# First adaLN modulation and the first input projection reworked into two halves of the model dimension

A Trainium2 kernel in raw Bass, reviewed for correctness before it was run.

## The reference

~~~python
import math
import jax, jax.numpy as jnp
from jax import lax
import numpy as np
D_MODEL = 1024
BATCH = 1
SEQ = 512
DEPTH = 1
CHUNK = 64
EPS = 1e-6
NEG = -1e30
SWA_HEADS = 8
SWA_KV_HEADS = 2
SWA_HEAD_DIM = 64
SWA_WINDOW = 128
SWA_WINDOW_CHUNKS = SWA_WINDOW // CHUNK
MLA_HEADS = 8
MLA_Q_RANK = 256
MLA_KV_RANK = 128
MLA_NOPE_DIM = 64
MLA_ROPE_DIM = 32
MLA_V_DIM = 64
MLA_Q_BLOCK = 128
ROPE_THETA = 10000.0
SWA_Q_COLS = SWA_HEADS * SWA_HEAD_DIM
SWA_KV_COLS = SWA_KV_HEADS * SWA_HEAD_DIM
IN_COLS = SWA_Q_COLS + 2 * SWA_KV_COLS + MLA_Q_RANK + MLA_KV_RANK + MLA_ROPE_DIM
D_MIX = SWA_HEADS * SWA_HEAD_DIM + MLA_HEADS * MLA_V_DIM
PEER_HEADS = 8
PEER_N_KEYS = 128
PEER_N_EXPERTS = PEER_N_KEYS * PEER_N_KEYS
PEER_KEY_DIM = 128
PEER_TOPK = 16
PEER_TOKEN_BLOCK = 128
kernel_name = "hybrid_swa_mla_peer_adaln_block"
def rms_norm(x, g):
    xf = x.astype(jnp.float32)
    y = xf * lax.rsqrt(jnp.mean(xf * xf, axis=-1, keepdims=True) + EPS)
    return (y * g.astype(jnp.float32)).astype(x.dtype)
def rope(x, positions):
    d = x.shape[-1]
    freqs = ROPE_THETA ** (-jnp.arange(0, d, 2, dtype=jnp.float32) / d)
    ang = positions.astype(jnp.float32)[..., None] * freqs
    cos = jnp.cos(ang)[:, :, None, :]
    sin = jnp.sin(ang)[:, :, None, :]
    xf = x.astype(jnp.float32)
    x1, x2 = xf[..., : d // 2], xf[..., d // 2:]
    return jnp.concatenate([x1 * cos - x2 * sin, x1 * sin + x2 * cos], axis=-1).astype(x.dtype)
def alibi_slopes(n_heads):
    return jnp.exp2(-8.0 * jnp.arange(1, n_heads + 1, dtype=jnp.float32) / n_heads)
def swa_mixer(q, k, v, positions, q_norm, k_norm, sinks):
    B, S = q.shape[0], q.shape[1]
    NC = S // CHUNK
    G = SWA_HEADS // SWA_KV_HEADS
    W = SWA_WINDOW_CHUNKS
    q = rms_norm(q, q_norm).astype(jnp.float32) * (SWA_HEAD_DIM ** -0.5)
    k = rms_norm(k, k_norm).astype(jnp.float32)
    qc = q.reshape(B, NC, CHUNK, SWA_KV_HEADS, G, SWA_HEAD_DIM)
    def band(t):
        tc = t.reshape((B, NC, CHUNK) + t.shape[2:])
        pad = [(0, 0), (W - 1, 0)] + [(0, 0)] * (tc.ndim - 2)
        tp = jnp.pad(tc, pad)
        return jnp.concatenate([tp[:, j:j + NC] for j in range(W)], axis=2)
    kb = band(k)
    vb = band(v.astype(jnp.float32))
    pb = band(positions)
    scores = jnp.einsum('bcqkgd,bcskd->bckgqs', qc, kb)
    pq = positions.reshape(B, NC, CHUNK)
    dist = jnp.abs(pq[..., :, None] - pb[..., None, :]).astype(jnp.float32)
    slopes = alibi_slopes(SWA_HEADS).reshape(SWA_KV_HEADS, G)
    scores = scores - slopes[None, None, :, :, None, None] * dist[:, :, None, None]
    key_chunk = jnp.arange(NC)[:, None] - (W - 1) + jnp.arange(W * CHUNK)[None, :] // CHUNK
    valid = key_chunk >= 0
    scores = jnp.where(valid[None, :, None, None, None, :], scores, NEG)
    sink = sinks.astype(jnp.float32).reshape(SWA_KV_HEADS, G)[None, None, :, :, None, None]
    m = jnp.maximum(jnp.max(scores, axis=-1, keepdims=True), sink)
    p = jnp.exp(scores - m)
    denom = jnp.sum(p, axis=-1, keepdims=True) + jnp.exp(sink - m)
    o = jnp.einsum('bckgqs,bcskd->bcqkgd', p / denom, vb)
    return o.reshape(B, S, SWA_HEADS * SWA_HEAD_DIM)
def mla_mixer(c_q, c_kv, k_rope, positions, q_a_norm, kv_a_norm, w_uq, w_ukv, q_norm, k_norm):
    B, S = c_q.shape[0], c_q.shape[1]
    H = MLA_HEADS
    q = (rms_norm(c_q, q_a_norm) @ w_uq).reshape(B, S, H, MLA_NOPE_DIM + MLA_ROPE_DIM)
    q = jnp.concatenate([q[..., :MLA_NOPE_DIM], rope(q[..., MLA_NOPE_DIM:], positions)], axis=-1)
    kv = (rms_norm(c_kv, kv_a_norm) @ w_ukv).reshape(B, S, H, MLA_NOPE_DIM + MLA_V_DIM)
    k_nope, v = kv[..., :MLA_NOPE_DIM], kv[..., MLA_NOPE_DIM:]
    kr = rope(k_rope[:, :, None, :], positions)
    k = jnp.concatenate([k_nope, jnp.broadcast_to(kr, (B, S, H, MLA_ROPE_DIM))], axis=-1)
    q = rms_norm(q, q_norm).astype(jnp.float32) * ((MLA_NOPE_DIM + MLA_ROPE_DIM) ** -0.5)
    k = rms_norm(k, k_norm).astype(jnp.float32)
    v = v.astype(jnp.float32)
    outs = []
    for i in range(S // MLA_Q_BLOCK):
        start, end = i * MLA_Q_BLOCK, (i + 1) * MLA_Q_BLOCK
        s = jnp.einsum('bqhd,bkhd->bhqk', q[:, start:end], k[:, :end])
        q_chunk = (start + jnp.arange(MLA_Q_BLOCK)) // CHUNK
        k_chunk = jnp.arange(end) // CHUNK
        s = jnp.where(k_chunk[None, :] <= q_chunk[:, None], s, NEG)
        p = jax.nn.softmax(s, axis=-1)
        outs.append(jnp.einsum('bhqk,bkhd->bqhd', p, v[:, :end]))
    return jnp.concatenate(outs, axis=1).reshape(B, S, H * MLA_V_DIM)
def peer_ffn(h, w_query, sub_keys, u_table, v_table):
    B, S, D = h.shape
    T = B * S
    K = PEER_TOPK
    xt = h.reshape(T, D)
    q = (xt @ w_query).reshape(T, PEER_HEADS, 2, PEER_KEY_DIM // 2).astype(jnp.float32)
    s = jnp.einsum('thpd,hpnd->thpn', q, sub_keys.astype(jnp.float32))
    s_top, i_top = lax.top_k(s, K)
    cand = (s_top[:, :, 0, :, None] + s_top[:, :, 1, None, :]).reshape(T, PEER_HEADS, K * K)
    best, bi = lax.top_k(cand, K)
    ia, ib = bi // K, bi % K
    e = (jnp.take_along_axis(i_top[:, :, 0], ia, axis=-1) * PEER_N_KEYS
         + jnp.take_along_axis(i_top[:, :, 1], ib, axis=-1))
    g = jax.nn.softmax(best, axis=-1).astype(h.dtype)
    def block_fn(args):
        xb, eb, gb = args
        a = jax.nn.gelu(jnp.einsum('tkd,td->tk', u_table[eb], xb), approximate=False)
        return jnp.einsum('tk,tkd->td', gb * a, v_table[eb])
    nb = T // PEER_TOKEN_BLOCK
    y = lax.map(block_fn, (xt.reshape(nb, PEER_TOKEN_BLOCK, D),
                           e.reshape(nb, PEER_TOKEN_BLOCK, PEER_HEADS * K),
                           g.reshape(nb, PEER_TOKEN_BLOCK, PEER_HEADS * K)))
    return y.reshape(B, S, D)
def hybrid_layer(x, c, positions, w_ada, b_ada, norm1_g, norm2_g, w_in,
                 swa_q_norm, swa_k_norm, swa_sinks, mla_q_a_norm, mla_kv_a_norm,
                 mla_w_uq, mla_w_ukv, mla_q_norm, mla_k_norm, w_out,
                 peer_w_query, peer_sub_keys, peer_u, peer_v):
    B, S, D = x.shape
    ada = c @ w_ada + b_ada
    shift1, scale1, gate1, shift2, scale2, gate2 = [t[:, None, :] for t in jnp.split(ada, 6, axis=-1)]
    h = rms_norm(x, norm1_g) * (1.0 + scale1) + shift1
    z = h @ w_in
    o0 = SWA_Q_COLS
    o1 = o0 + SWA_KV_COLS
    o2 = o1 + SWA_KV_COLS
    o3 = o2 + MLA_Q_RANK
    o4 = o3 + MLA_KV_RANK
    q_a = z[..., :o0].reshape(B, S, SWA_HEADS, SWA_HEAD_DIM)
    k_a = z[..., o0:o1].reshape(B, S, SWA_KV_HEADS, SWA_HEAD_DIM)
    v_a = z[..., o1:o2].reshape(B, S, SWA_KV_HEADS, SWA_HEAD_DIM)
    out_a = swa_mixer(q_a, k_a, v_a, positions, swa_q_norm, swa_k_norm, swa_sinks)
    out_b = mla_mixer(z[..., o2:o3], z[..., o3:o4], z[..., o4:], positions,
                      mla_q_a_norm, mla_kv_a_norm, mla_w_uq, mla_w_ukv, mla_q_norm, mla_k_norm)
    mix = jnp.concatenate([out_a, out_b], axis=-1).astype(x.dtype) @ w_out
    x = x + gate1 * mix
    h2 = rms_norm(x, norm2_g) * (1.0 + scale2) + shift2
    x = x + gate2 * peer_ffn(h2, peer_w_query, peer_sub_keys, peer_u, peer_v)
    return x
def setup_inputs(seed: int = 0) -> dict:
    key = jax.random.key(seed)
    ks = jax.random.split(key, 24)
    f32 = jnp.float32
    L = DEPTH
    def nrm(k, shape, scale):
        return jax.random.normal(k, shape, f32) * scale
    def gain(k, shape):
        return 1.0 + 0.05 * jax.random.normal(k, shape, f32)
    x = jax.random.normal(ks[0], (BATCH, SEQ, D_MODEL), f32)
    c = jax.random.normal(ks[1], (BATCH, D_MODEL), f32)
    positions = (jnp.arange(SEQ, dtype=jnp.int32)[None, :]
                 + jax.random.randint(ks[2], (BATCH, 1), 0, 1024, dtype=jnp.int32))
    return {
        'x': x,
        'c': c,
        'positions': positions,
        'w_ada': nrm(ks[3], (L, D_MODEL, 6 * D_MODEL), 0.5 * D_MODEL ** -0.5),
        'b_ada': nrm(ks[4], (L, 6 * D_MODEL), 0.02),
        'norm1_g': gain(ks[5], (L, D_MODEL)),
        'norm2_g': gain(ks[6], (L, D_MODEL)),
        'w_in': nrm(ks[7], (L, D_MODEL, IN_COLS), D_MODEL ** -0.5),
        'swa_q_norm': gain(ks[8], (L, SWA_HEAD_DIM)),
        'swa_k_norm': gain(ks[9], (L, SWA_HEAD_DIM)),
        'swa_sinks': nrm(ks[10], (L, SWA_HEADS), 1.0),
        'mla_q_a_norm': gain(ks[11], (L, MLA_Q_RANK)),
        'mla_kv_a_norm': gain(ks[12], (L, MLA_KV_RANK)),
        'mla_w_uq': nrm(ks[13], (L, MLA_Q_RANK, MLA_HEADS * (MLA_NOPE_DIM + MLA_ROPE_DIM)), MLA_Q_RANK ** -0.5),
        'mla_w_ukv': nrm(ks[14], (L, MLA_KV_RANK, MLA_HEADS * (MLA_NOPE_DIM + MLA_V_DIM)), MLA_KV_RANK ** -0.5),
        'mla_q_norm': gain(ks[15], (L, MLA_NOPE_DIM + MLA_ROPE_DIM)),
        'mla_k_norm': gain(ks[16], (L, MLA_NOPE_DIM + MLA_ROPE_DIM)),
        'w_out': nrm(ks[17], (L, D_MIX, D_MODEL), D_MIX ** -0.5),
        'peer_w_query': nrm(ks[18], (L, D_MODEL, PEER_HEADS * PEER_KEY_DIM), D_MODEL ** -0.5),
        'peer_sub_keys': nrm(ks[19], (L, PEER_HEADS, 2, PEER_N_KEYS, PEER_KEY_DIM // 2), (PEER_KEY_DIM // 2) ** -0.5),
        'peer_u': nrm(ks[20], (L, PEER_N_EXPERTS, D_MODEL), D_MODEL ** -0.5),
        'peer_v': nrm(ks[21], (L, PEER_N_EXPERTS, D_MODEL), PEER_HEADS ** -0.5),
    }
def reference(x, c, positions, w_ada, b_ada, norm1_g, norm2_g, w_in,
              swa_q_norm, swa_k_norm, swa_sinks, mla_q_a_norm, mla_kv_a_norm,
              mla_w_uq, mla_w_ukv, mla_q_norm, mla_k_norm, w_out,
              peer_w_query, peer_sub_keys, peer_u, peer_v):
    for l in range(DEPTH):
        x = hybrid_layer(x, c, positions, w_ada[l], b_ada[l], norm1_g[l], norm2_g[l], w_in[l],
                         swa_q_norm[l], swa_k_norm[l], swa_sinks[l], mla_q_a_norm[l], mla_kv_a_norm[l],
                         mla_w_uq[l], mla_w_ukv[l], mla_q_norm[l], mla_k_norm[l], w_out[l],
                         peer_w_query[l], peer_sub_keys[l], peer_u[l], peer_v[l])
    return x
_drawn_inputs = setup_inputs
def setup_inputs(seed=0):
    import zlib
    import numpy as np
    out = dict(_drawn_inputs(seed))
    spreads = {}
    factors = {'norm1_g': 4.591,
     'swa_q_norm': 6.842,
     'swa_k_norm': 7.026,
     'mla_q_a_norm': 8.0,
     'mla_kv_a_norm': 4.289,
     'mla_q_norm': 8.0,
     'mla_k_norm': 8.0,
     'norm2_g': 5.47}
    for name, (base, spread) in spreads.items():
        noise = np.random.default_rng([zlib.crc32(name.encode()), seed]).standard_normal(out[name].shape)
        drawn = base * np.exp(spread * noise) if base else spread * noise
        out[name] = __import__('jax').numpy.asarray(drawn.astype(out[name].dtype))
    for name, factor in factors.items():
        out[name] = (out[name] * factor).astype(out[name].dtype)
    return out
~~~

## The kernel before

This version passed the check below.

Parts that the change does not touch are left out, as marked.

~~~python
import concourse.bass as bass
from concourse import mybir
from concourse.alu_op_type import AluOpType as ALU
from contextlib import ExitStack
F32 = mybir.dt.float32
F32R = mybir.dt.float32r
I32 = mybir.dt.int32
U32 = mybir.dt.uint32
ACT = mybir.ActivationFunctionType
X = mybir.AxisListType.X
P = 128
D = 1024
T = 512
KD = D // P
TT = T // P
EPS = 1e-6
NEG = -1e30
SH, SKV, SD = 8, 2, 64
SG = SH // SKV
MH, NOPE, ROPE, VD = 8, 64, 32, 64
QK = NOPE + ROPE
QRANK, KVRANK = 256, 128
IN_COLS = SH * SD + 2 * SKV * SD + QRANK + KVRANK + ROPE
Z_K = SH * SD
Z_V = Z_K + SKV * SD
Z_CQ = Z_V + SKV * SD
Z_CKV = Z_CQ + QRANK
Z_KR = Z_CKV + KVRANK
ROPE_THETA = 10000.0
PH, NK, KTOP, PD = 8, 128, 16, 64
NT = NK
HB = 4
CH = 512
DOT_BANKS = (7, 0)
TORD = (3, 0, 1, 2)
ND = TT - 1
XT = 32
XR = P // XT
TD = ND * P - XT
SLOTS = PH * KTOP
SU = SLOTS + SLOTS // XR
S0, SEARCH, BUILD, GP, GB = 11, 17, P // (2 * HB), 16, 4
NROWS = 7
NC = KTOP // 2 * (KTOP + 1)
MASKED = 1e33
PW = 260
PI2_A, PI2_B, PI2_C = 6.28125, 0.0019350051879882812, 3.019916050e-07
ROUND = 12582912.0
def slope(h):
    return 2.0 ** (-8.0 * (h + 1) / SH)
def build(nc, xT, c, positions, position_cols, w_ada, b_ada, norm1_g, norm2_g, w_in, swa_q_norm, swa_k_norm,
# ... lines 52 to 54 left out
    with ctx:
        def sem(name):
            return ctx.enter_context(nc.semaphore(name))
        BASE = 16512
        END = 229344
# ... lines 60 to 157 left out
        ps = ctx.enter_context(nc.psum_tensor("ps", [P, 8, 512], F32))
        ada_ps = ps[:, 7, 0:6 * KD]
        abf = ps[:, 1, 0:2 * SLOTS].rearrange("p (a h k) -> p a h k", a=2, h=PH)
        gates = nc.dram_tensor("gates", (ND - 1, P, NT, P), F32).ap()
        gelus = nc.dram_tensor("gelus", (NT, P, TD), F32).ap()
        x1 = nc.dram_tensor("x1", (P, KD, T), F32).ap()
        more = nc.dram_tensor("more", (2, XT, SLOTS), F32).ap()
        keys = nc.dram_tensor("keys", (TT, P, 2 * PH * NK), F32).ap()
        x_in = sem("x_in")
        c_in = sem("c_in")
        small_in = sem("small_in")
        cols_in = sem("cols_in")
        up_in = sem("up_in")
        chunk_in = [sem(f"chunk_in{i}") for i in range(6)]
        chunk_used = [sem(f"chunk_used{i}") for i in range(6)]
        acc_done = sem("acc_done")
        const = sem("const")
# ... lines 175 to 181 left out
        ada_row_sb = sem("ada_row_sb")
        shift_ready = sem("shift_ready")
        half_done = sem("half_done")
        h_scaled = sem("h_scaled")
        h_ready = sem("h_ready")
        z_ps = sem("z_ps")
        z_sb = sem("z_sb")
        z_stat = sem("z_stat")
# ... lines 190 to 263 left out
        row_used = sem("row_used")
        aa_gelu = sem("aa_gelu")
        cc_ready = sem("cc_ready")
        t_in = [sem(f"t_in{b}") for b in range(3)]
        t_hi = sem("t_hi")
        u_lo = sem("u_lo")
        own_lo = sem("own_lo")
        v_lo = sem("v_lo")
        a_ps = sem("a_ps")
        gelu_done = sem("gelu_done")
        a_out = [sem(f"a_out{b}") for b in range(2)]
        gate_in = [sem(f"gate_in{b}") for b in range(2)]
        act_back = [sem(f"act_back{b}") for b in range(4)]
        c_mul = sem("c_mul")
        c_hi = sem("c_hi")
        c_lo = sem("c_lo")
        y_ps = sem("y_ps")
        y_sb = sem("y_sb")
        out_done = sem("out_done")
        dve_step = sem("dve_step")
        act_step = sem("act_step")
        pool_step = sem("pool_step")
        weights_of = {"ada": w_ada, "in": w_in, "out": w_out, "query": peer_w_query}
        chunks, slot, place, uses = [], [], {}, [0] * 6
        for kind, j, at in (("ada", 2, 0), ("ada", 3, 1), ("ada", 0, 3), ("ada", 1, 4), ("in", 1, 2), ("in", 2, 0), ("in", 0, 1),
                            ("ada", 4, 3), ("ada", 5, 4), ("ada", 8, 3), ("ada", 9, 4), ("out", 0, 2), ("out", 1, 0),
                            ("ada", 6, 5), ("ada", 7, 5), ("query", 0, 2), ("query", 1, 0), ("ada", 10, 5), ("ada", 11, 5)):
            place[kind, j] = len(chunks)
            chunks.append((kind, weights_of[kind], j, min(CH, weights_of[kind].shape[1] - j * CH)))
            slot.append((at, uses[at]))
            uses[at] += 1
        ada_order = [j for kind, _, j, _ in chunks if kind == "ada"]
        direct = [ada_order[1], ada_order[3]]
        prepared = [j for j in ada_order if j not in direct]
        def acc(j):
            return (accs_late if j in (6, 7, 10, 11) else accs)[:, prepared.index(j) % 2, :]
        def ada_at(col):
            return ps[:, 3, col:col + 1] if col < KD else ada_ps[:, col:col + 1]
        def row_ps(j):
            return ps[0:1, 4 + direct.index(j), :]
        def row_cols(j):
            return CH if j == direct[0] else CH // 2
        def ada_rows(j):
            at = T * (1 + direct.index(j))
            return pb[:].rearrange("p a j k -> p (a j k)")[0:1, at:at + CH]
        def chunk(n):
            at = slot[n][0]
            return ring[at][:] if at < 3 else spare[at - 3]
        NSMALL = 8
        units = [("s", b, None, g) for b in range(TT) for g in range(SG)] + \
                [("m", b, h, 0) for b in range(TT) for h in range(MH)]
        NU = len(units)
        NSU = TT * SG
        LATE = 5
        def score_bank(u, half):
            return (0, 1, 2, 7)[2 * (u % 2) + half]
        def heads_of(kind):
            return 2 if kind == "s" else 1
        def key_tiles(kind, b):
            if kind == "s":
                return [b] if b == 0 else [b - 1, b]
            return list(range(b + 1))
# ... lines 326 to 333 left out
        parts = {("out", 0): (whi0, wlo2), ("out", 1): (whi1, wlo0), ("query", 0): (whi0, wlo2), ("query", 1): (whi1, wlo0)}
        z_order = (1, 2, 0)
        def z_bank(q):
            return q % 6 if q < 2 * TT else 6
        build_at = {p: S0 + (p - 1) * (SEARCH + BUILD) + SEARCH for p in range(1, TT)}
# ... lines 339 to 343 left out
        FILL, PAUSES, LAST = {1: 9, 2: 10, 3: 10}, 15, NT - 4
# ... lines 345 to 360 left out
        D_LAST = tuple(range(KD // 2, KD)) + tuple(range(KD // 2))
# ... lines 362 to 366 left out
        NGROUPS = 2 * sum(steps_of.values())
# ... lines 368 to 375 left out
        def _(sp):
            def load_chunk(n):
                at, before = slot[n]
                if before:
                    sp.wait_ge(chunk_used[at], before)
                _, w, j, cols = chunks[n]
                sp.dma_start(chunk(n)[:, :, 0:cols],
                             w[:, j * CH:j * CH + cols].rearrange("(k p) n -> p k n", p=P)).then_inc(chunk_in[at], 16)
            sp.dma_start(cT[:], c).then_inc(c_in, 16)
            sp.dma_start(res[:], xT).then_inc(x_in, 16)
            load_chunk(0)
            load_chunk(1)
            for n in range(2, place["out", 1]):
                load_chunk(n)
            sp.wait_ge(mt_ps, 4 * TT)
            load_chunk(place["out", 1])
            sp.wait_ge(o_sb, NU)
            for n in range(place["ada", 6], place["ada", 10]):
                load_chunk(n)
            sp.wait_ge(mix_ps, KD)
            sp.dma_start(skT[:], sub_keys).then_inc(sk_in, 16)
            def load_tile(m):
# ... lines 398 to 402 left out
                sp.dma_start(raw[m % 3][:], src).then_inc(t_in[m % 3], 16)
            load_chunk(place["ada", 10])
            for m in range(2):
                load_tile(m)
            load_chunk(place["ada", 11])
            load_tile(2)
            sp.wait_ge(x1_ready, KD)
            sp.dma_start(x1, res[:]).then_inc(x1_out, 16)
            for p in range(1, TT):
                sp.wait_ge(s_copied, p + 1)
                sp.dma_start(keys[p], sout[p][:].rearrange("p a n -> p (a n)")).then_inc(s_out[p % 2], 16)
            def send_gates(p, part):
                sp.wait_ge(g_sb, p * 2 * BUILD + 2)
                part_ = slice(part * (NT // GP), (part + 1) * (NT // GP))
                sp.dma_start(gates[p - 1, :, part_, :], stage[:, part_, :]).then_inc(g_out, 16)
            def load_weights(n):
# ... lines 419 to 454 left out
            sp.wait_ge(row_used, 2 * SU - 5)
            sp.dma_start(res[:, KD // 2:KD, :], x1[:, KD // 2:KD, :]).then_inc(x1_in[0], 16)
            sp.wait_ge(row_used, 2 * SU)
            sp.dma_start(res[:, 0:KD // 2, :], x1[:, 0:KD // 2, :]).then_inc(x1_in[1], 16)
            for i, d in enumerate(D_LAST):
                sp.wait_ge(y_sb, i + 1)
                sp.dma_start(outT[d], res[:, d, :]).then_inc(out_done, 16)
            sp.wait_ge(out_done, 16 * KD)
        @block.gpsimd
# ... lines 464 to 516 left out
        def _(act):
            steps = [0]
            def settled(ins):
                steps[0] += 1
                ins.then_inc(act_step, 1)
                act.wait_ge(act_step, steps[0])
            act.sem_inc(gelu_done, 1)
            act.sem_inc(g_sb, 2)
            for b in range(2):
                act.sem_inc(a_out[b], 16)
            act.dma_start(b_cols[:], b_ada).then_inc(cols_in, 16)
            act.dma_start(g1[:], norm1_g).then_inc(cols_in, 16)
            act.dma_start(g2[:], norm2_g).then_inc(cols_in, 16)
            def load_small():
                act.dma_start(posq[:], position_cols).then_inc(small_in, 16)
                act.dma_start(g_swa[:, 0, :], swa_q_norm.partition_broadcast(P)).then_inc(small_in, 16)
                act.dma_start(g_swa[:, SH, :], swa_k_norm.partition_broadcast(P)).then_inc(small_in, 16)
                act.dma_start(g_cq[:], mla_q_a_norm.partition_broadcast(P)).then_inc(small_in, 16)
                act.dma_start(g_ckv[:], mla_kv_a_norm.partition_broadcast(P)).then_inc(small_in, 16)
                act.dma_start(g_mla[0:QK, :], mla_norms).then_inc(small_in, 16)
                act.dma_start(sinks[:], swa_sinks.partition_broadcast(P)).then_inc(small_in, 16)
                act.dma_start(posk_i, positions.partition_broadcast(P)).then_inc(small_in, 16)
            act.wait_ge(eps_ready, 1)
            nc.scalar.activation(spent[:, 0:1], eps[:], ACT.Sqrt)
            act.wait_ge(x_in, 16)
            for k in range(KD):
                nc.scalar.activation(hT[:, k, :], res[:, k, :], ACT.Square).then_inc(sq1, 1)
            act.wait_ge(const, 1)
            act.wait_ge(ms1, 1)
            nc.scalar.activation(rstd1, ps[:, 6, :], ACT.Sqrt, bias=eps[:], scale=1.0 / D).then_inc(sd1, 1)
            for j in direct:
                act.wait_ge(ada_row, direct.index(j) + 1)
                nc.scalar.activation(ada_rows(j)[:, 0:row_cols(j)], row_ps(j)[:, 0:row_cols(j)], ACT.Copy).then_inc(ada_row_sb, 1)
                if j == direct[0]:
                    load_small()
            act.wait_ge(shift_ready, 1)
            for k in range(KD):
                act.wait_ge(h_scaled, k + 1)
                nc.scalar.activation(hT[:, k, :], hT[:, k, :], ACT.Identity, bias=ada[:, k:k + 1]).then_inc(h_ready, 1)
            act.dma_start(wuq[:], mla_w_uq.rearrange("(k p) n -> p k n", p=P)).then_inc(up_in, 16)
            act.dma_start(wukv[:], mla_w_ukv).then_inc(up_in, 16)
            def copy_z(n, tt):
                q = z_order.index(n) * TT + tt
                cols = chunks[place["in", n]][3]
                act.wait_ge(z_ps, q + 1)
                dst, src = z[:, tt, n * CH:n * CH + cols], ps[:, z_bank(q), 0:cols]
                if n == 0:
                    dst = dst.rearrange("p (g v d) -> p v g d", v=SKV, g=SG)
                    src = src.rearrange("p (v g d) -> p v g d", v=SKV, g=SG)
                nc.scalar.activation(dst, src, ACT.Copy).then_inc(z_sb, 1)
                act.wait_ge(z_sb, q + 1)
            def square_queries(tt):
                if tt:
                    act.wait_ge(zq_summed, tt)
                nc.scalar.activation(zsq_q, z[:, tt, 0:Z_K], ACT.Square).then_inc(zq_stat, 1)
            for tt in range(TT):
                copy_z(1, tt)
                settled(nc.scalar.activation(zsq_cq[:, 0:QRANK], z[:, tt, Z_CQ:Z_CKV], ACT.Square,
                                             accum_out=ss[:, tt, 10:11]))
                nc.scalar.activation(zsq_k[:, tt, :], z[:, tt, Z_K:Z_V], ACT.Square).then_inc(z_stat, 1)
            act.wait_ge(ang_ready, 1)
            nc.scalar.activation(trig[:].rearrange("p t s f -> p (t s f)"), kvm_flat[:, 1024:1024 + TT * 32],
# ... lines 579 to 632 left out
            root_heads(1)
            act.wait_ge(chunk_used[0], 2)
            copy_projections(2)
            root_queries(2)
# ... lines 637 to 662 left out
            def copy_pt(u):
                kind, b, _, _ = units[u]
                act.wait_ge(pt_ps, u + 1)
                if u >= 2:
                    act.wait_ge(o_ps, u - 1)
                slots_ = slice(0, 4) if kind == "s" and b > 0 else slice(1, 4, 2) if kind == "s" else slice(0, b + 1)
                nc.scalar.activation(pt[:, u % 2, slots_, :], ps[:, 4 + u % 2, :].rearrange("p (s q) -> p s q", q=P)[:, slots_, :],
                                     ACT.Copy).then_inc(pt_sb, 1)
            exponentials(0)
            whi, n = parts["out", 0][0], place["out", 0]
            for u in range(NU):
                if u + 1 < NU:
# ... lines 675 to 678 left out
                if u == 16:
                    act.wait_ge(chunk_in[slot[n][0]], 16 * (slot[n][1] + 1))
                    act.wait_ge(chunk_used[1], uses[1])
                if 16 <= u < 16 + KD:
                    last = nc.scalar.activation(whi[:, u - 16, :], chunk(n)[:, u - 16, :], ACT.Copy)
# ... lines 684 to 689 left out
            def high_w(key):
                n = place[key]
                act.wait_ge(chunk_in[slot[n][0]], 16 * (slot[n][1] + 1))
                nc.scalar.activation(parts[key][0][:], chunk(n), ACT.Copy).then_inc(w_hi, 1)
            act.wait_ge(o_sb, NU)
            for k in range(KD // 2, KD):
# ... lines 696 to 698 left out
            for k in range(KD):
                act.wait_ge(x1_ready, k + 1)
                nc.scalar.activation(h2T[:, k, :], res[:, k, :], ACT.Square).then_inc(sq2, 1)
                if k == 4:
                    high_w(("query", 0))
            act.wait_ge(ms2, 1)
            nc.scalar.activation(rms2[:], ps[:, 5, 0:TT], ACT.Sqrt, bias=eps[:], scale=1.0 / D).then_inc(sd2, 1)
            for k in range(KD):
                act.wait_ge(h2_scaled, k + 1)
                nc.scalar.activation(h2hi[:, k, :], h2T[:, k, :], ACT.Identity,
                                     bias=ada[:, 3 * KD + k:3 * KD + k + 1])\
                    .then_inc(h2_hi, 1)
            high_w(("query", 1))
# ... lines 712 to 722 left out
            act.wait_ge(const, 3)
            act.wait_ge(chunk_used[5], uses[5])
            act.wait_ge(h2_split, KD)
            for p in range(TT):
# ... lines 727 to 735 left out
            act.wait_ge(s_copied, TT)
            act.sem_inc(gelu_done, 1)
            def gelu(n):
                act.wait_ge(a_ps, n + 1)
# ... lines 740 to 743 left out
            def weigh_one_hot(p, i, half):
# ... lines 745 to 748 left out
                for t in range(HB):
                    col = (2 * i + half) * HB + t
                    last = nc.scalar.activation(ohW[half][:, t, :], eqI[:, half, t, :], ACT.Copy, scale=wS[:, col:col + 1])
                last.then_inc(ohw_ready, 1)
            def copy_gates(p, i, half):
                q, col = group(p, i, half), (2 * i + half) * HB
                act.wait_ge(oh_used, q + 3)
                nc.scalar.activation(stage[:, :, col:col + HB],
                                     ps[:, 2 + half, :].rearrange("p (t i) -> p i t", t=HB), ACT.Copy).then_inc(g_sb, 1)
            def weights(p):
# ... lines 759 to 797 left out
        def _(pe):
            def arrived(n):
                at, before = slot[n]
                pe.wait_ge(chunk_in[at], 16 * (before + 1))
            def modulation(j):
                order = prepared.index(j)
                pe.wait_ge(acc_done, order + 1)
                for q in range(CH // P):
                    col = j * (CH // P) + q
                    last = nc.tensor.matmul(ada_at(col), acc(j)[:, q * P:(q + 1) * P],
                                            ones[:, 0:1], start=True, stop=True)
                last.then_inc(ada_done, 1)
            def modulation_row(j):
                n = place["ada", j]
                arrived(n)
                for k in range(KD):
                    last = nc.tensor.matmul(row_ps(j)[:, 0:row_cols(j)], cT[:, k:k + 1], chunk(n)[:, k, 0:row_cols(j)],
                                            start=(k == 0), stop=(k == KD - 1))
                last.then_inc(ada_row, 1)
            def modulation_turned(j):
                if row_cols(j) < CH:
                    pe.wait_ge(half_done, 1)
                for q in range(row_cols(j) // P, CH // P):
                    nc.tensor.matmul(ada_at(j * (CH // P) + q), accs[:, 0, q * P:(q + 1) * P], ones[:, 0:1], start=True, stop=True)
                pe.wait_ge(ada_row_sb, direct.index(j) + 1)
                for q in range(row_cols(j) // P):
                    last = nc.tensor.matmul(ada_at(j * (CH // P) + q), ada_rows(j)[:, q * P:(q + 1) * P], ones[0:1, 0:1],
                                            start=True, stop=True)
                last.then_inc(ada_done, 1)
                pe.sem_inc(chunk_used[slot[place["ada", j]][0]], 1)
            pe.sem_inc(oh_used, 2)
            pe.wait_ge(const, 3)
            pe.wait_ge(c_in, 16)
            for k in range(KD):
                pe.wait_ge(sq1, k + 1)
                last = nc.tensor.matmul(ps[:, 6, :], ones[:], hT[:, k, :], start=(k == 0), stop=(k == KD - 1))
            last.then_inc(ms1, 1)
            modulation_row(ada_order[1])
            modulation(ada_order[0])
            modulation_turned(ada_order[1])
            modulation_row(ada_order[3])
            modulation(ada_order[2])
            modulation_turned(ada_order[3])
            def z_tile(n, tt):
                at = place["in", n]
                q = z_order.index(n) * TT + tt
                if tt == 0:
                    arrived(at)
                if q >= 2 * TT:
                    pe.wait_ge(z_sb, max(q, 6))
                elif q >= 6:
                    pe.wait_ge(z_sb, q - 5)
                cols = chunks[at][3]
                for k in range(KD):
                    if q == 0:
                        pe.wait_ge(h_ready, k + 1)
                    last = nc.tensor.matmul(ps[:, z_bank(q), 0:cols], hT[:, k, tt * P:(tt + 1) * P],
                                            chunk(at)[:, k, 0:cols], start=(k == 0), stop=(k == KD - 1))
                last.then_inc(z_ps, 1)
                if q in (2, 3, 6, 8):
                    modulation({2: 4, 3: 5, 6: 8, 8: 9}[q])
                if tt == TT - 1:
                    pe.wait_ge(z_ps, q + 1)
                    pe.sem_inc(chunk_used[slot[at][0]], 1)
            for n in z_order[:2]:
                for tt in range(TT):
                    z_tile(n, tt)
            z_tile(0, 0)
            pe.wait_ge(z_sb, 2 * TT)
            for tt in range(TT):
                pe.wait_ge(zn_ready, tt + 1)
                for f, c0 in enumerate((Z_K, Z_CQ, Z_CQ + P, Z_CKV)):
                    last = nc.tensor.transpose(ps[:, tt, f * P:(f + 1) * P], z[:, tt, c0:c0 + P], ident[:])
                last.then_inc(zt_ps, 1)
            def turn_queries(tt):
                pe.wait_ge(zqn_ready, tt + 1)
                if tt == 0:
                    pe.wait_ge(up_sb, 2 * TT)
                for g in range(SG):
                    last = nc.tensor.transpose(ps[:, tt, g * P:(g + 1) * P], z[:, tt, g * P:(g + 1) * P], ident[:])
                last.then_inc(zq_ps, 1)
            pe.wait_ge(up_in, 32)
            pe.wait_ge(zt_sb, TT)
            def project(tt):
                cols = slice(tt * P, (tt + 1) * P)
                if tt >= 1:
                    pe.wait_ge(up_sb, 2 * tt - 1)
                for bank, c0, n in ((0, 0, 512), (1, 512, 256)):
                    for k in range(2):
                        last = nc.tensor.matmul(ps[:, bank, 0:n], kcT[:, 1 + k, cols], wuq[:, k, c0:c0 + n],
                                                start=(k == 0), stop=(k == 1))
# ... lines 889 to 909 left out
            project(0)
            z_tile(0, 1)
            project(1)
            z_tile(0, 2)
            project(2)
            z_tile(0, 3)
            turn_heads(0)
            project(3)
            def scores(u):
# ... lines 919 to 925 left out
                if u == NSU:
                    pe.wait_ge(mt_sb, 4 * TT)
                q = slice(b * P, (b + 1) * P)
                tiles = key_tiles(kind, b)
                keys_ = slice(tiles[0] * P, (b + 1) * P)
                if kind == "s":
                    c0 = 512 - len(tiles) * P
                    for half in range(2):
                        rows = slice(half * SD, (half + 1) * SD)
                        last = nc.tensor.matmul(ps[:, score_bank(u, half), c0:512], qTs[rows, j0, q], kcT[rows, 0, keys_],
                                                start=True, stop=True)
# ... lines 937 to 940 left out
            def transposes(u):
# ... lines 942 to 945 left out
                if LATE < u <= LATE + 8:
                    pe.wait_ge(mt_sb, 8 + u - LATE)
                for slot, j, c0, _ in pt_slots(kind, b):
                    last = nc.tensor.transpose(ps[:, 4 + u % 2, slot * P:(slot + 1) * P],
                                               p_view(u, kind)[:, j, c0:c0 + P], ident[:])
                last.then_inc(pt_ps, 1)
            def values(u):
# ... lines 953 to 956 left out
                tiles = key_tiles(kind, b)
                for slot, j, _, kb in pt_slots(kind, b):
                    half = j if kind == "s" else sub % 2
                    if kind == "s":
                        v = z[:, kb, Z_V + half * SD:Z_V + (half + 1) * SD]
                    else:
                        v0 = sub * (NOPE + VD) + NOPE
                        v = kvm[:, kb, v0:v0 + VD]
                    last = nc.tensor.matmul(ps[64 * half:64 * half + 64, 3 * (u % 2) + 3, 0:P], v, pt[:, u % 2, slot, :],
                                            start=(kb == tiles[0]), stop=(kb == tiles[-1]))
                last.then_inc(o_ps, 1)
# ... lines 968 to 1046 left out
            def key_scores(tt):
                for h in range(PH):
                    if tt == 0:
                        pe.wait_ge(qp_sb, h + 1)
                    for half in range(2):
                        rows_ = slice(PD * half, PD * (half + 1))
                        last = nc.tensor.matmul(ps[:, 4 * (1 - tt % 2) + 2 * half + h // 4, (h % 4) * P:(h % 4 + 1) * P],
                                                qpT[rows_, h, TORD[tt] * P:(TORD[tt] + 1) * P], skT[rows_, h, :], start=True, stop=True)
# ... lines 1055 to 1062 left out
            def turn_tokens(part, done):
# ... lines 1064 to 1068 left out
                for k in range(KD):
                    cols = slice(k * P, (k + 1) * P)
                    last = nc.tensor.transpose(x_tok[:, cols], part[:, cols], ident[:])
                last.then_inc(x_tok_ready, 1)
            def dot(n):
# ... lines 1074 to 1076 left out
                for k in range(KD):
                    cols = slice(k * P, (k + 1) * P)
                    nc.tensor.matmul(out, hi[n % 3][:, cols], dense(h2hi, k), start=(k == 0), stop=False)
                    nc.tensor.matmul(out, hi[n % 3][:, cols], dense(h2lo, k), start=False, stop=False)
# ... lines 1081 to 1110 left out
            def mix(n):
# ... lines 1112 to 1116 left out
                for d in (1, 2, 3, 6, 7, 4, 5, 0) if n == 0 else range(KD):
# ... lines 1118 to 1121 left out
                    if n == 0 and d == 0:
                        pe.wait_ge(gelu_done, NT + 2)
                    cols = slice(d * P, (d + 1) * P)
                    out = ps[:, d, 0:TD]
                    nc.tensor.matmul(out, hi[m % 3][:, cols], chi[n % 4][:], start=(n == 0), stop=False)
# ... lines 1127 to 1133 left out
            for d in D_LAST:
                cols = slice(d * P, (d + 1) * P)
                out = ps[:, d, 0:TD]
                for n in range(NT - 2, NT):
# ... lines 1138 to 1147 left out
        def _(dve):
            steps = [0]
            def settled(ins):
                steps[0] += 1
                ins.then_inc(dve_step, 1)
                dve.wait_ge(dve_step, steps[0])
            tt_ = nc.vector.tensor_tensor
            def reverse(rstd, sd):
                dve.wait_ge(sd, 1)
                settled(nc.vector.reciprocal(rstd, rstd))
            def modulate(j):
                n = place["ada", j]
                order = prepared.index(j)
                at, before = slot[n]
                dve.wait_ge(chunk_in[at], 16 * (before + 1))
                if order >= 2:
                    dve.wait_ge(ada_done, ada_order.index(prepared[order - 2]) + 1)
                sums = acc(j)
                settled(nc.vector.tensor_scalar(sums, chunk(n)[:, 0, :], cT[:, 0:1], None, ALU.mult))
                for k in range(1, KD):
                    settled(nc.vector.scalar_tensor_tensor(out=sums, in0=chunk(n)[:, k, :], scalar=cT[:, k:k + 1],
                                                           in1=sums, op0=ALU.mult, op1=ALU.add))
                dve.sem_inc(chunk_used[at], 1)
                dve.sem_inc(acc_done, 1)
            def modulation(piece, chunks_done):
                dve.wait_ge(ada_done, chunks_done)
                cols = slice(piece * KD, (piece + 1) * KD)
                settled(tt_(ada[:, cols], ps[:, 3, cols] if piece == 0 else ada_ps[:, cols], b_cols[:, cols], ALU.add))
            dve.wait_ge(c_in, 16)
            modulate(prepared[0])
            reverse(rstd1, sd1)
            modulate(prepared[1])
            def modulate_half(j):
                n = place["ada", j]
                at, before = slot[n]
                cols = slice(row_cols(j), CH)
                dve.wait_ge(chunk_in[at], 16 * (before + 1))
                dve.wait_ge(ada_done, 1)
                sums = accs[:, 0, cols]
                settled(nc.vector.tensor_scalar(sums, chunk(n)[:, 0, cols], cT[:, 0:1], None, ALU.mult))
                for k in range(1, KD):
                    settled(nc.vector.scalar_tensor_tensor(out=sums, in0=chunk(n)[:, k, cols], scalar=cT[:, k:k + 1],
                                                           in1=sums, op0=ALU.mult, op1=ALU.add))
                dve.sem_inc(half_done, 1)
            modulate_half(direct[1])
            dve.wait_ge(cols_in, 48)
            modulation(1, 2)
            settled(nc.vector.scalar_tensor_tensor(out=gs[:], in0=ada[:, KD:2 * KD], scalar=1.0, in1=g1[:],
                                                   op0=ALU.add, op1=ALU.mult))
            for k in range(KD):
                nc.vector.scalar_tensor_tensor(out=hT[:, k, :], in0=res[:, k, :], scalar=gs[:, k:k + 1], in1=rstd1,
                                               op0=ALU.mult, op1=ALU.mult).then_inc(h_scaled, 1)
                if k == 1:
                    modulation(0, 4)
                    dve.sem_inc(shift_ready, 1)
            for f in range(ROPE // 2):
                last = nc.vector.memset(freq[:, f:f + 1], ROPE_THETA ** (-2.0 * f / ROPE))
            settled(last)
            dve.wait_ge(small_in, 16 * NSMALL)
            tt_(g_mla[0:QK, 0:1], g_mla[0:QK, 0:1], g_mla[0:QK, 1:2], ALU.mult)
            settled(tt_(g_swa[:, 0, :], g_swa[:, 0, :], g_swa[:, SH, :], ALU.mult))
            settled(nc.vector.tensor_scalar(g_mla[0:QK, 0:1], g_mla[0:QK, 0:1], QK ** -0.5, None, ALU.mult))
            settled(nc.vector.tensor_scalar(g_swa[:, 0, :], g_swa[:, 0, :], SD ** -0.5, None, ALU.mult))
            nc.vector.tensor_copy(g_swa[:, 1:SKV, :], g_swa[:, 0, :].unsqueeze(1).to_broadcast([P, SKV - 1, SD]))
            nc.vector.tensor_copy(posk, posk_i)
            settled(nc.vector.tensor_copy(posqf[:], posq[:]))
            for sc in range(2):
                settled(tt_(ang[:, :, sc, :], posqf[:].unsqueeze(2).to_broadcast([P, TT, ROPE // 2]),
                            freq[:].unsqueeze(1).to_broadcast([P, TT, ROPE // 2]), ALU.mult))
                nc.vector.tensor_scalar(turns[:, :, sc, :], ang[:, :, sc, :], 0.15915494309189535,
                                        0.25 if sc == 0 else 0.0, ALU.mult, ALU.add)
            settled(nc.vector.memset(sm[:], 0.0))
            settled(nc.vector.tensor_scalar(turns, turns, ROUND, None, ALU.add))
            settled(nc.vector.tensor_scalar(turns, turns, ROUND, None, ALU.subtract))
            for part in (PI2_A, PI2_B, PI2_C):
                settled(nc.vector.scalar_tensor_tensor(out=ang.rearrange("p t s f -> p (t s f)"),
                                                       in0=turns.rearrange("p t s f -> p (t s f)"), scalar=-part,
                                                       in1=ang.rearrange("p t s f -> p (t s f)"), op0=ALU.mult, op1=ALU.add))
            settled(nc.vector.tensor_scalar(ang[:, :, 0, :], ang[:, :, 0, :], 1.5707963267948966, None, ALU.add))
            nc.vector.tensor_scalar(ang, ang, 3.1415925, -3.1415925, ALU.min, ALU.max).then_inc(ang_ready, 1)
            for b in range(TT):
                k0 = 0 if b else P
                settled(nc.vector.tensor_scalar(distm[:, b, k0:256], posk[:, (b - 1) * P + k0:(b + 1) * P],
                                                posqf[:, b:b + 1], None, ALU.subtract))
                settled(nc.vector.scalar_tensor_tensor(out=distm[:, b, k0:256], in0=distm[:, b, k0:256], scalar=-1.0,
                                                       in1=distm[:, b, k0:256], op0=ALU.mult, op1=ALU.max))
                if b:
                    nc.vector.memset(distm[0:64, b, 0:64], MASKED)
                    nc.vector.memset(distm[64:128, b, 0:128], MASKED)
                settled(nc.vector.memset(distm[0:64, b, 192:256], MASKED))
            for j in prepared[2:6]:
                modulate(j)
            for tt in range(TT):
                dve.wait_ge(z_stat, tt + 1)
# ... lines 1242 to 1310 left out
            def bias_and_max(u):
# ... lines 1312 to 1316 left out
                if kind == "s":
                    k0 = 256 - nk
                    for j in range(2):
                        last = nc.vector.scalar_tensor_tensor(out=pb[:, u % 4, j, 1 + k0:257], in0=distm[:, b, k0:256],
                                                              scalar=-slope(j * SG + j0), in1=ps[:, score_bank(u, j), 256 + k0:512],
                                                              op0=ALU.mult, op1=ALU.add)
                    settled(last)
                    nc.vector.tensor_reduce(nm[:, u % 4, :], pb[:, u % 4, :, 1 + k0:258], X, ALU.max, negate=True).then_inc(biased, 1)
                else:
                    settled(nc.vector.memset(ps[0:64, u % 3, b * P + 64:(b + 1) * P], NEG))
# ... lines 1327 to 1361 left out
            def low_w(key, count):
                dve.wait_ge(w_hi, count)
                whi, wlo = parts[key]
                tt_(wlo[:], chunk(place[key]), whi[:].bitcast(F32), ALU.subtract).then_inc(w_split, 1)
            for piece in (2, 4):
                modulation(piece, 8)
# ... lines 1368 to 1375 left out
            for m in range(KD):
                dve.wait_ge(mix_ps, m + 1)
                nc.vector.scalar_tensor_tensor(out=res[:, m, :], in0=ps[:, m % 4, :], scalar=ada[:, 2 * KD + m:2 * KD + m + 1],
                                               in1=res[:, m, :], op0=ALU.mult, op1=ALU.add).then_inc(x1_ready, 1)
                if m == 4:
                    modulate(7)
# ... lines 1382 to 1583 left out
            for i, d in enumerate(D_LAST):
# ... lines 1585 to 1587 left out
                nc.vector.scalar_tensor_tensor(out=res[:, d, :], in0=ps[:, d, :], scalar=ada[:, 5 * KD + d:5 * KD + d + 1],
                                               in1=res[:, d, :], op0=ALU.mult, op1=ALU.add).then_inc(y_sb, 1)
def kernel(**inputs):
    import numpy as np
# ... lines 1592 to 1617 left out
    args = {n: nc.dram_tensor(f"in_{n}", v.shape, mybir.dt.from_np(v.dtype), kind="ExternalInput").ap()
            for n, v in sent.items()}
    args["outT"] = nc.dram_tensor("out_T", (KD, P, T), F32, kind="ExternalOutput").ap()
# ... lines 1621 to 1624 left out
~~~

## The change

The change shortens the start of the kernel by letting the first input projection begin before all of shift1 and scale1 is known. The adaLN weight chunks are loaded in the order scale-low, shift-low, `in` chunk 1, scale-high, shift-high. VectorE and ScalarE then scale and shift `hT` four k-tiles at a time. TensorE runs the first half of the contraction for the four token tiles in banks 0 to 3 while the second modulation half is prepared, then closes those groups. All modulation columns now sit in bank 7, which frees bank 3 for the fourth token tile.

~~~diff
--- before.py
+++ after.py
@@ -284,9 +284,9 @@
         act_step = sem("act_step")
         pool_step = sem("pool_step")
         weights_of = {"ada": w_ada, "in": w_in, "out": w_out, "query": peer_w_query}
         chunks, slot, place, uses = [], [], {}, [0] * 6
-        for kind, j, at in (("ada", 2, 0), ("ada", 3, 1), ("ada", 0, 3), ("ada", 1, 4), ("in", 1, 2), ("in", 2, 0), ("in", 0, 1),
+        for kind, j, at in (("ada", 2, 0), ("ada", 0, 3), ("in", 1, 2), ("ada", 3, 1), ("ada", 1, 4), ("in", 2, 0), ("in", 0, 1),
                             ("ada", 4, 3), ("ada", 5, 4), ("ada", 8, 3), ("ada", 9, 4), ("out", 0, 2), ("out", 1, 0),
                             ("ada", 6, 5), ("ada", 7, 5), ("query", 0, 2), ("query", 1, 0), ("ada", 10, 5), ("ada", 11, 5)):
             place[kind, j] = len(chunks)
             chunks.append((kind, weights_of[kind], j, min(CH, weights_of[kind].shape[1] - j * CH)))
@@ -297,9 +297,9 @@
         prepared = [j for j in ada_order if j not in direct]
         def acc(j):
             return (accs_late if j in (6, 7, 10, 11) else accs)[:, prepared.index(j) % 2, :]
         def ada_at(col):
-            return ps[:, 3, col:col + 1] if col < KD else ada_ps[:, col:col + 1]
+            return ada_ps[:, col:col + 1]
         def row_ps(j):
             return ps[0:1, 4 + direct.index(j), :]
         def row_cols(j):
             return CH if j == direct[0] else CH // 2
@@ -543,15 +543,18 @@
                 nc.scalar.activation(hT[:, k, :], res[:, k, :], ACT.Square).then_inc(sq1, 1)
             act.wait_ge(const, 1)
             act.wait_ge(ms1, 1)
             nc.scalar.activation(rstd1, ps[:, 6, :], ACT.Sqrt, bias=eps[:], scale=1.0 / D).then_inc(sd1, 1)
-            for j in direct:
+            def copy_row(j):
                 act.wait_ge(ada_row, direct.index(j) + 1)
                 nc.scalar.activation(ada_rows(j)[:, 0:row_cols(j)], row_ps(j)[:, 0:row_cols(j)], ACT.Copy).then_inc(ada_row_sb, 1)
-                if j == direct[0]:
-                    load_small()
-            act.wait_ge(shift_ready, 1)
+            copy_row(direct[0])
+            load_small()
             for k in range(KD):
+                if k == KD // 2:
+                    copy_row(direct[1])
+                if k % (KD // 2) == 0:
+                    act.wait_ge(shift_ready, 1 + k // (KD // 2))
                 act.wait_ge(h_scaled, k + 1)
                 nc.scalar.activation(hT[:, k, :], hT[:, k, :], ACT.Identity, bias=ada[:, k:k + 1]).then_inc(h_ready, 1)
             act.dma_start(wuq[:], mla_w_uq.rearrange("(k p) n -> p k n", p=P)).then_inc(up_in, 16)
             act.dma_start(wukv[:], mla_w_ukv).then_inc(up_in, 16)
@@ -831,14 +834,32 @@
             for k in range(KD):
                 pe.wait_ge(sq1, k + 1)
                 last = nc.tensor.matmul(ps[:, 6, :], ones[:], hT[:, k, :], start=(k == 0), stop=(k == KD - 1))
             last.then_inc(ms1, 1)
+            modulation(ada_order[0])
             modulation_row(ada_order[1])
-            modulation(ada_order[0])
             modulation_turned(ada_order[1])
+            def first_product(tt, half):
+                if (tt, half) == (0, 0):
+                    arrived(place["in", 1])
+                for k in range(half * KD // 2, (half + 1) * KD // 2):
+                    if tt == 0:
+                        pe.wait_ge(h_ready, k + 1)
+                    last = nc.tensor.matmul(ps[:, z_bank(tt), :], hT[:, k, tt * P:(tt + 1) * P], chunk(place["in", 1])[:, k, :],
+                                            start=(k == 0), stop=(k == KD - 1))
+                return last
+            for tt in range(TT - 1):
+                first_product(tt, 0)
             modulation_row(ada_order[3])
             modulation(ada_order[2])
+            first_product(TT - 1, 0)
             modulation_turned(ada_order[3])
+            for tt in range(TT):
+                first_product(tt, 1).then_inc(z_ps, 1)
+            modulation(4)
+            modulation(5)
+            pe.wait_ge(z_ps, TT)
+            pe.sem_inc(chunk_used[slot[place["in", 1]][0]], 1)
             def z_tile(n, tt):
                 at = place["in", n]
                 q = z_order.index(n) * TT + tt
                 if tt == 0:
@@ -848,21 +869,18 @@
                 elif q >= 6:
                     pe.wait_ge(z_sb, q - 5)
                 cols = chunks[at][3]
                 for k in range(KD):
-                    if q == 0:
-                        pe.wait_ge(h_ready, k + 1)
                     last = nc.tensor.matmul(ps[:, z_bank(q), 0:cols], hT[:, k, tt * P:(tt + 1) * P],
                                             chunk(at)[:, k, 0:cols], start=(k == 0), stop=(k == KD - 1))
                 last.then_inc(z_ps, 1)
-                if q in (2, 3, 6, 8):
-                    modulation({2: 4, 3: 5, 6: 8, 8: 9}[q])
+                if q in (6, 8):
+                    modulation({6: 8, 8: 9}[q])
                 if tt == TT - 1:
                     pe.wait_ge(z_ps, q + 1)
                     pe.sem_inc(chunk_used[slot[at][0]], 1)
-            for n in z_order[:2]:
-                for tt in range(TT):
-                    z_tile(n, tt)
+            for tt in range(TT):
+                z_tile(2, tt)
             z_tile(0, 0)
             pe.wait_ge(z_sb, 2 * TT)
             for tt in range(TT):
                 pe.wait_ge(zn_ready, tt + 1)
@@ -1168,16 +1186,15 @@
                     settled(nc.vector.scalar_tensor_tensor(out=sums, in0=chunk(n)[:, k, :], scalar=cT[:, k:k + 1],
                                                            in1=sums, op0=ALU.mult, op1=ALU.add))
                 dve.sem_inc(chunk_used[at], 1)
                 dve.sem_inc(acc_done, 1)
-            def modulation(piece, chunks_done):
+            def modulation(piece, chunks_done, k0=0, k1=KD):
                 dve.wait_ge(ada_done, chunks_done)
-                cols = slice(piece * KD, (piece + 1) * KD)
-                settled(tt_(ada[:, cols], ps[:, 3, cols] if piece == 0 else ada_ps[:, cols], b_cols[:, cols], ALU.add))
+                cols = slice(piece * KD + k0, piece * KD + k1)
+                settled(tt_(ada[:, cols], ada_ps[:, cols], b_cols[:, cols], ALU.add))
             dve.wait_ge(c_in, 16)
             modulate(prepared[0])
             reverse(rstd1, sd1)
-            modulate(prepared[1])
             def modulate_half(j):
                 n = place["ada", j]
                 at, before = slot[n]
                 cols = slice(row_cols(j), CH)
@@ -1188,19 +1205,26 @@
                 for k in range(1, KD):
                     settled(nc.vector.scalar_tensor_tensor(out=sums, in0=chunk(n)[:, k, cols], scalar=cT[:, k:k + 1],
                                                            in1=sums, op0=ALU.mult, op1=ALU.add))
                 dve.sem_inc(half_done, 1)
+            def scale_half(half):
+                k0, k1 = half * KD // 2, (half + 1) * KD // 2
+                modulation(1, 1 + 2 * half, k0, k1)
+                settled(nc.vector.scalar_tensor_tensor(out=gs[:, k0:k1], in0=ada[:, KD + k0:KD + k1], scalar=1.0, in1=g1[:, k0:k1],
+                                                       op0=ALU.add, op1=ALU.mult))
+                for k in range(k0, k1):
+                    nc.vector.scalar_tensor_tensor(out=hT[:, k, :], in0=res[:, k, :], scalar=gs[:, k:k + 1], in1=rstd1,
+                                                   op0=ALU.mult, op1=ALU.mult).then_inc(h_scaled, 1)
+            def shift_half(half):
+                modulation(0, 2 + 2 * half, half * KD // 2, (half + 1) * KD // 2)
+                dve.sem_inc(shift_ready, 1)
+            dve.wait_ge(cols_in, 48)
+            scale_half(0)
+            shift_half(0)
+            modulate(prepared[1])
             modulate_half(direct[1])
-            dve.wait_ge(cols_in, 48)
-            modulation(1, 2)
-            settled(nc.vector.scalar_tensor_tensor(out=gs[:], in0=ada[:, KD:2 * KD], scalar=1.0, in1=g1[:],
-                                                   op0=ALU.add, op1=ALU.mult))
-            for k in range(KD):
-                nc.vector.scalar_tensor_tensor(out=hT[:, k, :], in0=res[:, k, :], scalar=gs[:, k:k + 1], in1=rstd1,
-                                               op0=ALU.mult, op1=ALU.mult).then_inc(h_scaled, 1)
-                if k == 1:
-                    modulation(0, 4)
-                    dve.sem_inc(shift_ready, 1)
+            scale_half(1)
+            shift_half(1)
             for f in range(ROPE // 2):
                 last = nc.vector.memset(freq[:, f:f + 1], ROPE_THETA ** (-2.0 * f / ROPE))
             settled(last)
             dve.wait_ge(small_in, 16 * NSMALL)
~~~

## The check

The check is the build for the chip, then a run in the instruction-level simulator with its race detector on. The run must end, and the outputs must be finite and agree with the reference within bounds. The ways it can end:

A. it passes
B. a data race: two accesses to the same memory (SBUF, PSUM or DRAM) that nothing orders, a PSUM bank conflict among them
C. a semaphore race: a wait that different increments can meet, or an increment or clear that is not ordered with a wait and can change what the wait sees
D. deadlock or hang: instructions wait on each other for ever, whether the build finds the cycle, the simulator stops, or the run times out
E. NaN or inf turns up in an output or on the way
F. wrong values: finite, but they differ from the reference by more than the check allows
G. a read of memory that was never written or still holds another tile's data, or an access out of bounds
H. the build refuses the kernel: no space, an operand or instruction that the hardware rules do not allow, or a check of the builder such as low-precision accumulation
I. the chip stops the program with an error

## The review, before the run

**Derived tables.** `ada_order` becomes [2, 0, 3, 1, 4, 5, 8, 9, …], `direct` = [0, 1] and `prepared` = [2, 3, 4, 5, 8, 9, …]. The order of chunks within each ring slot is unchanged, so the `before` counts still hold. Slot 3 is now released first by TensorE in `modulation_turned(0)`, and slot 1 by VectorE in `modulate(3)`. Each is still released once per use.

**Deadlock.**
- TensorE: `modulation(2)` needs `acc_done` 1. `modulation_turned(0)` needs `ada_row_sb` 1, which ScalarE gives after `sd1`.
- VectorE: `scale_half(0)` needs `ada_done` 1 and `shift_half(0)` needs 2. ScalarE can then raise `h_ready` to 4, which is what `first_product(0, 0)` needs.
- Second half: `modulation(3)` needs `acc_done` 2. `modulation_turned(1)` needs `half_done` 1 and `ada_row_sb` 2; ScalarE copies that row at k = 4, after its first four tiles. `ada_done` then reaches 3 and 4, `shift_ready` 2 and `h_ready` 8.
- `modulation(4)` and `modulation(5)` need `acc_done` 3 and 4. VectorE reaches those after `small_in` and chunk loads that already have their releases. No cycle found.

**Counts.** `z_ps` gets four increments from `first_product(tt, 1)`, then `z_tile(2, tt)` continues to 8. `copy_z(1, tt)` waits for tt + 1. The later waits on `z_sb` and `ada_done` keep their meaning.

**accs.** `modulate_half(1)` overwrites `accs[:, 0, 256:512]` after `ada_done` 1, when `modulation(2)` has read it. `modulate(4)` overwrites it only after `shift_half(1)` has seen `ada_done` 4. Safe.

**hT, ada, gs.** The halves are disjoint. Bias reads wait for `shift_ready` 1 or 2. The writes to `ada` and `gs` are settled before use.

**Open accumulation groups.** Banks 0 to 3 hold partial sums while other matmuls run, but those go to banks 5 and 7. No `start=True` lands in an open group's bank. Bank 3 no longer holds modulation columns. Shapes are fine: `in` chunk 1 is a full 512 columns.

**Bank 7: the least trusted place.** Before, `ada_at` kept columns 0..7 in bank 3 and the rest in bank 7. VectorE could therefore read scale1 from bank 7 while TensorE produced shift1 in bank 3. Now `return ada_ps[:, col:col + 1]` puts both in bank 7, and the reads come in halves between the writes.

- First half: VectorE reads `ps[:, 7, 8:12]` in `modulation(1, 1, 0, 4)`, waiting only for `ada_done` 1. TensorE, after that same increment, runs `modulation_row(0)` and then writes `ps[:, 7, 0:4]` in `modulation_turned(0)`. Its only wait there is `ada_row_sb` 1, from ScalarE's copy, which does not depend on the VectorE read.
- Second half: VectorE raises `half_done`, then reads `ps[:, 7, 12:16]` after `ada_done` 3. TensorE waits for that `half_done`, raised before the read, and writes columns 6 and 7, then 4 and 5. Again nothing makes the write wait for the read.

The reads of `shift_half` are covered: the first precedes `acc_done` 2, and the last precedes `shift_ready` 2, then `h_ready`, then `modulation(4)`.

The bytes differ in both open pairs, so values should be right. The bank and all four quadrants are the same, however. The Trainium skill's PSUM page says a TensorE write and a VectorE read of one bank and quadrant collide even at disjoint columns, and should be guarded by bank. Timing may separate them: `modulation_row(0)` and `first_product(TT - 1, 0)` run in between. A detector that follows semaphore order would not count that. One that needs actual overlap, or works by bytes, would let it through.

**Numerics.** The contraction order per output is still k = 0..7, and the modulation algebra is unchanged.

Chances: A 0.31, B 0.60, C 0.02, D 0.02, E 0.01, F 0.02, G 0.01, H 0.01, I 0.00.

Forecast: B

## The result

The version failed with a data race.

~~~text
PsumBankConflict: PSUM bank conflict (core 0): PE WRITE(ps) and the earlier DVE READ(ps) both use PSUM bank 7, partitions 0-31, and nothing orders them: the earlier instruction is DVE instruction #10 and engine PE is only synchronized with DVE instructions through #8. Two engines may not access one 2048-byte PSUM bank within the same 32-partition quadrant at the same time, reads included and whether or not their bytes overlap (here partitions 0-127 on DVE and 0-127 on PE): the bank is one single-ported RAM per partition and the hardware does not arbitrate. On trn2 the NEFF runs to completion and NRT reports TRAINIUM_NC_ERROR_TYPE_PSUM_COLLISION (NRT_EXEC_COMPLETED_WITH_ERR, code 1004), a colliding read can return corrupted data and a colliding Activation or DVE write is mostly dropped; measured for every pairing of a PE write, an Activation read or write and a DVE read or write in one block, clean across quadrants and across banks. Order the two with a semaphore wait, or put them on different banks. (neuron-cc's scheduler fences such pairs, in a pass concourse does not run; Tile serializes the accesses to each PSUM bank.)
Prior Instruction I-14651 : DVE TensorTensor wait:S[ada_done]>=1 out=[dt.float32@ada_55_set+8:[[48, 128], [1, 4]]] in=[dt.float32@ps_set+3592:[[4096, 128], [1, 4]], dt.float32@b_cols_54_set+8:[[48, 128], [1, 4]]] op=AluOpType.add  update:S[dve_step]++1
Current Instruction I-5834 :  PE Matmult wait:S[ada_row_sb]>=1 out=[dt.float32@ps_set+3584:[[4096, 128], [1, 1]]] in=[dt.float32@ones_51_set:[[128, 1], [1, 1]], dt.float32@pb_79_set+512:[[2080, 1], [1, 128]]] start_tensor_calc=True stop_tensor_calc=True tile_size=(32, 128) tile_position=(0, 0) 
~~~

## The repair

A later version passed the same check. Against the failing version:

~~~diff
--- before.py
+++ after.py
@@ -292,19 +292,19 @@
             chunks.append((kind, weights_of[kind], j, min(CH, weights_of[kind].shape[1] - j * CH)))
             slot.append((at, uses[at]))
             uses[at] += 1
         ada_order = [j for kind, _, j, _ in chunks if kind == "ada"]
         direct = [ada_order[1], ada_order[3]]
         prepared = [j for j in ada_order if j not in direct]
         def acc(j):
             return (accs_late if j in (6, 7, 10, 11) else accs)[:, prepared.index(j) % 2, :]
         def ada_at(col):
-            return ada_ps[:, col:col + 1]
+            return ps[:, 6, col:col + 1] if col < KD else ada_ps[:, col:col + 1]
         def row_ps(j):
             return ps[0:1, 4 + direct.index(j), :]
         def row_cols(j):
             return CH if j == direct[0] else CH // 2
         def ada_rows(j):
             at = T * (1 + direct.index(j))
             return pb[:].rearrange("p a j k -> p (a j k)")[0:1, at:at + CH]
         def chunk(n):
             at = slot[n][0]
@@ -1184,19 +1184,19 @@
                 settled(nc.vector.tensor_scalar(sums, chunk(n)[:, 0, :], cT[:, 0:1], None, ALU.mult))
                 for k in range(1, KD):
                     settled(nc.vector.scalar_tensor_tensor(out=sums, in0=chunk(n)[:, k, :], scalar=cT[:, k:k + 1],
                                                            in1=sums, op0=ALU.mult, op1=ALU.add))
                 dve.sem_inc(chunk_used[at], 1)
                 dve.sem_inc(acc_done, 1)
             def modulation(piece, chunks_done, k0=0, k1=KD):
                 dve.wait_ge(ada_done, chunks_done)
                 cols = slice(piece * KD + k0, piece * KD + k1)
-                settled(tt_(ada[:, cols], ada_ps[:, cols], b_cols[:, cols], ALU.add))
+                settled(tt_(ada[:, cols], ps[:, 6, cols] if piece == 0 else ada_ps[:, cols], b_cols[:, cols], ALU.add))
             dve.wait_ge(c_in, 16)
             modulate(prepared[0])
             reverse(rstd1, sd1)
             def modulate_half(j):
                 n = place["ada", j]
                 at, before = slot[n]
                 cols = slice(row_cols(j), CH)
                 dve.wait_ge(chunk_in[at], 16 * (before + 1))
                 dve.wait_ge(ada_done, 1)
~~~

## Which parts matter

Each of these was run through the same check:

- only the part of the repair at lines 301 to 301 (from `return ada_ps[:, col:col + 1]`) of the failing version: read memory that it had not written, or went out of bounds ("RuntimeError: Attempt to read data for psum tensor ps (id: 1) accessed memory that's uninitialized")
- only the part of the repair at lines 1193 to 1193 (from `settled(tt_(ada[:, cols], ada_ps[:, cols], b_cols[:, cols], ALU.add))`) of the failing version: failed with a data race, as before

## Why

The fault is the new `ada_at`, `return ada_ps[:, col:col + 1]`, together with its reader `ps[:, 3, cols] if piece == 0 else ada_ps[:, cols]`, which became plain `ada_ps[:, cols]`. Before the change, shift1 (columns 0 to 7) went to bank 3 and scale1 (columns 8 to 15) to bank 7. After it, both go to bank 7. VectorE's read of scale1 could run beside TensorE's writes of shift1 before the change too, but in another bank; the new halves make two such pairs, now in one bank.

The addresses in the message identify both accesses. One partition row of `ps` is 8 × 512 = 4096 floats, and bank 7 starts at 7 × 512 = 3584.
- The DVE read at 3592 for four elements is columns 8 to 11, made by `modulation(1, 1 + 2 * half, k0, k1)` in `scale_half(0)`.
- The PE write at 3584 is column 0. Its operand `pb_79_set+512` is `ada_rows(0)`, since `at = T * (1 + direct.index(j))` gives 512. So it is q = 0 of `modulation_turned(ada_order[1])`.

TensorE's order is `modulation(2)`, `modulation_row(0)`, `modulation_turned(0)`. The first raises `ada_done` to 1, which lets VectorE's read go. The last waits only for `ada_row_sb` 1, given by ScalarE's copy of the row. That copy waits for `ada_row` and follows the `Sqrt`; it does not depend on the VectorE read.

The counts in the message fit. `modulate(prepared[0])` is one `tensor_scalar` and seven `scalar_tensor_tensor`, so instructions 1 to 8. The reciprocal is 9 and the read is 10. TensorE's last knowledge of VectorE is `acc_done` 1, raised after number 8.

By the same reading, the second half holds another open pair. `scale_half(1)` reads columns 12 to 15 after `ada_done` 3. `modulation_turned(1)` writes columns 6, 7, 4 and 5 after `half_done` 1 and `ada_row_sb` 2, both of which can precede that read. The simulator stopped at the first pair, so no run shows the second by itself.

The repair has two lines, and both are needed. The writer sends columns below `KD` to bank 6, and the reader takes piece 0 from bank 6.
- With only the writer's line, the run ended on an uninitialised PSUM read. That fits `shift_half(0)` reading bank 7, columns 0 to 3, which nothing has written by then; the printed text does not name the instruction.
- With only the reader's line, shift1 is still written to bank 7 and the data race remains.

The pair is a cure, because scale1 is read in one bank while shift1 is written in another. Bank 6 is free by then. It held the mean square read by `nc.scalar.activation(rstd1, ps[:, 6, :], ACT.Sqrt, ...)`, and TensorE's first new write there follows `ada_row_sb` 1, raised by a later ScalarE instruction. The read in `shift_half(0)` precedes `half_done` and `acc_done` 2, which stand before the second half's writes. The read in `shift_half(1)` precedes `shift_ready` 2, then the last `h_ready`, on which the rest of `first_product` waits. In the z tiles, `z_bank` returns 6 only from q = 8.

The chunk order, the split of the product and the split scaling remained in the passing version and needed no repair. A semaphore raised when VectorE's scale read completes and waited for by TensorE's shift write, in each half, should also work, but was not run. The evidence does not settle whether the two accesses overlap in time.

## On a chip

It can do harm on a chip: the Trainium skill's PSUM page says that a TensorE write and a VectorE read of one bank and quadrant, even at disjoint columns, raise the collision error (status 1004) when they overlap, and the reader mostly gets wrong data, here scale1. If the two never meet in time, the values should be right, because the columns differ. Nothing shown measures that timing.

## The review in hindsight

The review forecast B and named the exact pair that the tool reported: the read of `ps[:, 7, 8:12]` after `ada_done` 1 against the write of `ps[:, 7, 0:4]` in `modulation_turned(0)`. The deciding step was to list every wait in front of the write and ask where each is raised: "Its only wait there is `ada_row_sb` 1, from ScalarE's copy, which does not depend on the VectorE read." It also judged by bank and quadrant instead of by column, and compared with the earlier split over banks 3 and 7.

The chance it left for a pass rested on the detector perhaps needing real overlap or working by bytes. The message shows that it goes by bank and quadrant and by synchronisation: "engine PE is only synchronized with DVE instructions through #8". The second-half pair that the review named agrees with the code, but no run isolates it.

## What to carry to other kernels

When a change moves results into a PSUM bank that already holds others, list every read and write of the whole bank, not of the columns, and find the wait that orders each pair across engines. A wait that lets the reader start says nothing about the writer's next write; look for an increment, raised once the read has completed, that the writer waits for. Splitting a step into halves can put reads between writes that used to follow one another, so redo this for each half. Move the writer and the reader to a new bank together: each line alone failed here.
